# FFN inner product: hi/lo split of the gated activations handed over per column chunk, with the PE, ScalarE and VectorE waits recounted

A Trainium2 kernel in raw Bass, reviewed for correctness before it was run.

## The reference

~~~python
import math
import jax, jax.numpy as jnp
from jax import lax
import numpy as np
D_MODEL = 1024
BATCH = 1
SEQ = 1024
DEPTH = 1
DEC_BATCH = 8
DEC_SEQ = 8
PAST_LEN = 4096
PAGE_SIZE = 128
A_HEADS = 6
A_HEAD_DIM = 64
A_WIDTH = A_HEADS * A_HEAD_DIM
DECAY_LORA = 64
ICLR_LORA = 64
GATE_LORA = 128
A_COLS = 3 * A_WIDTH + DECAY_LORA + ICLR_LORA + GATE_LORA
B_HEADS = 6
B_NOPE_DIM = 64
B_ROPE_DIM = 32
B_V_DIM = 64
B_WIDTH = B_HEADS * B_V_DIM
KV_RANK = 256
ROPE_BASE = 10000.0
B_COLS = B_HEADS * (B_NOPE_DIM + B_ROPE_DIM) + KV_RANK + B_ROPE_DIM
Q_BLOCK = 128
C_GROUPS = 4
C_GROUP_DIM = 64
C_WIDTH = C_GROUPS * C_GROUP_DIM
POOL_WINDOWS = (2, 4, 8, 16)
POOL_PREFIX = 15
IN_COLS = A_COLS + B_COLS + C_WIDTH
D_FF = 2816
CONV_WIDTH = 3
NORM_EPS = 1e-6
GN_EPS = A_HEAD_DIM * 1e-5
kernel_name = 'hymba_rwkv7_mla_pool_convglu_step'
def rmsnorm(x, g):
    xf = x.astype(jnp.float32)
    y = xf * lax.rsqrt(jnp.mean(xf * xf, axis=-1, keepdims=True) + NORM_EPS)
    return (y * g.astype(jnp.float32)).astype(x.dtype)
def rope_tables(pos):
    inv = ROPE_BASE ** (-jnp.arange(0, B_ROPE_DIM, 2, dtype=jnp.float32) / B_ROPE_DIM)
    ang = pos.astype(jnp.float32)[:, None] * inv[None, :]
    return jnp.cos(ang), jnp.sin(ang)
def apply_rope(x, cos, sin):
    xf = x.astype(jnp.float32)
    h = xf.shape[-1] // 2
    x1, x2 = xf[..., :h], xf[..., h:]
    return jnp.concatenate([x1 * cos - x2 * sin, x1 * sin + x2 * cos], axis=-1).astype(x.dtype)
def rwkv7_mix(pa, shift_prev, wkv_prev, p):
    Bn, T, _ = pa.shape
    prev = jnp.concatenate([shift_prev[:, None].astype(pa.dtype), pa[:, :-1]], axis=1)
    s = (pa + (prev - pa) * p['mu_shift']).astype(jnp.float32)
    o1, o2, o3 = A_WIDTH, 2 * A_WIDTH, 3 * A_WIDTH
    o4 = o3 + DECAY_LORA
    o5 = o4 + ICLR_LORA
    r, k, v = s[..., :o1], s[..., o1:o2], s[..., o2:o3]
    wd, ad, gd = s[..., o3:o4], s[..., o4:o5], s[..., o5:]
    w_log = -jax.nn.softplus(-(p['decay_w0'] + jnp.tanh(wd) @ p['decay_w2'])) - 0.5
    decay = jnp.exp(-jnp.exp(w_log))
    a = jax.nn.sigmoid(p['iclr_a0'] + ad @ p['iclr_a2'])
    g = jax.nn.sigmoid(gd) @ p['gate_g2']
    hd = lambda t: t.reshape(Bn, T, A_HEADS, A_HEAD_DIM)
    kk = hd(k * p['k_k'])
    kk = kk * lax.rsqrt(jnp.maximum(jnp.sum(kk * kk, axis=-1, keepdims=True), 1e-24))
    k = k * (1.0 + (a - 1.0) * p['k_a'])
    rh, kh, vh, wh, ah = hd(r), hd(k), hd(v), hd(decay), hd(a)
    xs = tuple(jnp.moveaxis(t, 1, 0) for t in (rh, wh, kh, vh, -kk, kk * ah))
    def step(S, inp):
        r_t, w_t, k_t, v_t, a_t, b_t = inp
        sa = jnp.einsum('bhij,bhj->bhi', S, a_t)
        S = S * w_t[:, :, None, :] + sa[..., None] * b_t[:, :, None, :] + v_t[..., None] * k_t[:, :, None, :]
        return S, jnp.einsum('bhij,bhj->bhi', S, r_t)
    S_T, ys = lax.scan(step, wkv_prev.astype(jnp.float32), xs)
    y = jnp.moveaxis(ys, 0, 1)
    mu = jnp.mean(y, axis=-1, keepdims=True)
    var = jnp.mean(jnp.square(y - mu), axis=-1, keepdims=True)
    y = ((y - mu) * lax.rsqrt(var + GN_EPS)).reshape(Bn, T, A_WIDTH) * p['lnx_w'] + p['lnx_b']
    bonus = (jnp.sum(rh * kh * p['r_k'], axis=-1, keepdims=True) * vh).reshape(Bn, T, A_WIDTH)
    out = (y + bonus) * g
    return out.astype(pa.dtype), pa[:, -1], S_T
def mla_mix(pb, pos, past, p):
    Bn, T, _ = pb.shape
    qn_end = B_HEADS * B_NOPE_DIM
    qr_end = qn_end + B_HEADS * B_ROPE_DIM
    c_end = qr_end + KV_RANK
    q_nope = pb[..., :qn_end].reshape(Bn, T, B_HEADS, B_NOPE_DIM)
    q_rope = pb[..., qn_end:qr_end].reshape(Bn, T, B_HEADS, B_ROPE_DIM)
    ckv = rmsnorm(pb[..., qr_end:c_end], p['kv_norm_g'])
    cos, sin = rope_tables(pos)
    q_rope = apply_rope(q_rope, cos[:, None], sin[:, None])
    kr = apply_rope(pb[..., c_end:], cos, sin)
    q_lat = jnp.einsum('bthd,chd->bthc', q_nope, p['w_uk'])
    scale = (B_NOPE_DIM + B_ROPE_DIM) ** -0.5
    f32 = jnp.float32
    if past is None:
        nb = T // Q_BLOCK
        blocks = lambda t: jnp.moveaxis(t.reshape((Bn, nb, Q_BLOCK) + t.shape[2:]), 1, 0)
        def attend(blk):
            ql, qr, qp = blk
            sc = (jnp.einsum('bqhc,bkc->bhqk', ql, ckv, preferred_element_type=f32)
                  + jnp.einsum('bqhr,bkr->bhqk', qr, kr, preferred_element_type=f32)) * scale
            sc = jnp.where(pos[None, :] <= qp[:, None], sc, -jnp.inf)
            pr = jax.nn.softmax(sc, axis=-1)
            return jnp.einsum('bhqk,bkc->bqhc', pr, ckv.astype(f32))
        o = lax.map(attend, (blocks(q_lat), blocks(q_rope), pos.reshape(nb, Q_BLOCK)))
        o_lat = jnp.moveaxis(o, 0, 1).reshape(Bn, T, B_HEADS, KV_RANK)
    else:
        ckv_past, kr_past = past
        L = ckv_past.shape[1]
        s_past = (jnp.einsum('bqhc,blc->bhql', q_lat, ckv_past, preferred_element_type=f32)
                  + jnp.einsum('bqhr,blr->bhql', q_rope, kr_past, preferred_element_type=f32)) * scale
        s_new = (jnp.einsum('bqhc,bkc->bhqk', q_lat, ckv, preferred_element_type=f32)
                 + jnp.einsum('bqhr,bkr->bhqk', q_rope, kr, preferred_element_type=f32)) * scale
        s_new = jnp.where(pos[None, :] <= pos[:, None], s_new, -jnp.inf)
        pr = jax.nn.softmax(jnp.concatenate([s_past, s_new], axis=-1), axis=-1)
        o_lat = (jnp.einsum('bhql,blc->bqhc', pr[..., :L], ckv_past.astype(f32))
                 + jnp.einsum('bhqk,bkc->bqhc', pr[..., L:], ckv.astype(f32)))
    out = jnp.einsum('bthc,chd->bthd', o_lat, p['w_uv']).reshape(Bn, T, B_WIDTH)
    return out.astype(pb.dtype), ckv, kr
def pool_mix(pc, pool_prev, pos, p):
    Bn, T, _ = pc.shape
    u = jnp.concatenate([pool_prev.astype(pc.dtype), pc], axis=1)
    uf = u.astype(jnp.float32)
    cs = jnp.concatenate([jnp.zeros((Bn, 1, C_WIDTH), jnp.float32), jnp.cumsum(uf, axis=1)], axis=1)
    end = cs[:, POOL_PREFIX + 1:]
    groups = []
    for gi, w in enumerate(POOL_WINDOWS):
        sl = slice(gi * C_GROUP_DIM, (gi + 1) * C_GROUP_DIM)
        start = cs[:, POOL_PREFIX + 1 - w:POOL_PREFIX + 1 - w + T, sl]
        cnt = jnp.minimum(pos + 1, w).astype(jnp.float32)[None, :, None]
        groups.append((end[..., sl] - start) / cnt - uf[:, POOL_PREFIX:, sl])
    d = jnp.stack(groups, axis=2)
    y = jnp.einsum('btgc,gcd->btgd', d, p['pool_w']).reshape(Bn, T, C_WIDTH) * p['pool_scale']
    return y.astype(pc.dtype), u[:, -POOL_PREFIX:]
def conv_ffn(xn, conv_prev, p):
    Bn, T, _ = xn.shape
    h = xn @ p['w_up']
    up, gate = h[..., :D_FF], h[..., D_FF:]
    gx = jnp.concatenate([conv_prev.astype(h.dtype), gate], axis=1)
    gc = p['conv_b'] + p['conv_w'][0] * gx[:, 0:T]
    for j in range(1, CONV_WIDTH):
        gc = gc + p['conv_w'][j] * gx[:, j:j + T]
    hh = jax.nn.silu(gc) * up
    return hh @ p['w_down'], gx[:, T:]
def decoder_layer(x, pos, shift_prev, wkv_prev, pool_prev, conv_prev, mla_past, p):
    xn = rmsnorm(x, p['g_mix'])
    proj = xn @ p['w_in']
    pa = proj[..., :A_COLS]
    pb = proj[..., A_COLS:A_COLS + B_COLS]
    pc = proj[..., A_COLS + B_COLS:]
    ya, shift_new, wkv_new = rwkv7_mix(pa, shift_prev, wkv_prev, p)
    yb, ckv_new, kr_new = mla_mix(pb, pos, mla_past, p)
    yc, pool_new = pool_mix(pc, pool_prev, pos, p)
    x = x + jnp.concatenate([ya, yb, yc], axis=-1) @ p['w_out']
    yf, conv_new = conv_ffn(rmsnorm(x, p['g_ffn']), conv_prev, p)
    x = x + yf
    return x, (ckv_new, kr_new, wkv_new, shift_new, pool_new, conv_new)
def stack_layers(outs, i):
    return jnp.stack([o[i] for o in outs], axis=0)
def setup_inputs(seed: int = 0) -> dict:
    key = jax.random.key(seed)
    ks = jax.random.split(key, 40)
    f32 = jnp.float32
    nrm = lambda k, shape, sc: jax.random.normal(k, shape, f32) * sc
    n_pages = PAST_LEN // PAGE_SIZE
    n_pool = (DEC_BATCH * n_pages * 5) // 4
    page_table = jax.random.permutation(ks[4], n_pool)[:DEC_BATCH * n_pages].reshape(DEC_BATCH, n_pages).astype(jnp.int32)
    return {
        'x_prompt': nrm(ks[0], (BATCH, SEQ, D_MODEL), 1.0),
        'x_sample': nrm(ks[1], (DEC_BATCH, DEC_SEQ, D_MODEL), 1.0),
        'cache_kv_latent': nrm(ks[2], (DEPTH, n_pool, PAGE_SIZE, KV_RANK), 1.0),
        'cache_k_rope': nrm(ks[3], (DEPTH, n_pool, PAGE_SIZE, B_ROPE_DIM), 1.0),
        'page_table': page_table,
        'state_wkv': nrm(ks[5], (DEPTH, DEC_BATCH, A_HEADS, A_HEAD_DIM, A_HEAD_DIM), 0.5),
        'state_shift': nrm(ks[6], (DEPTH, DEC_BATCH, A_COLS), 1.0),
        'state_pool': nrm(ks[7], (DEPTH, DEC_BATCH, POOL_PREFIX, C_WIDTH), 1.0),
        'state_conv': nrm(ks[8], (DEPTH, DEC_BATCH, CONV_WIDTH - 1, D_FF), 1.0),
        'norm_mix_g': 1.0 + nrm(ks[9], (DEPTH, D_MODEL), 0.05),
        'w_in': nrm(ks[10], (DEPTH, D_MODEL, IN_COLS), D_MODEL ** -0.5),
        'mu_shift': jax.random.uniform(ks[11], (DEPTH, A_COLS), f32),
        'decay_w0': -2.0 + nrm(ks[12], (DEPTH, A_WIDTH), 0.5),
        'decay_w2': nrm(ks[13], (DEPTH, DECAY_LORA, A_WIDTH), DECAY_LORA ** -0.5),
        'iclr_a0': nrm(ks[14], (DEPTH, A_WIDTH), 0.1),
        'iclr_a2': nrm(ks[15], (DEPTH, ICLR_LORA, A_WIDTH), ICLR_LORA ** -0.5),
        'gate_g2': nrm(ks[16], (DEPTH, GATE_LORA, A_WIDTH), GATE_LORA ** -0.5),
        'k_k': 0.85 + nrm(ks[17], (DEPTH, A_WIDTH), 0.05),
        'k_a': 1.0 + nrm(ks[18], (DEPTH, A_WIDTH), 0.05),
        'r_k': nrm(ks[19], (DEPTH, A_HEADS, A_HEAD_DIM), 0.1),
        'lnx_w': 1.0 + nrm(ks[20], (DEPTH, A_WIDTH), 0.05),
        'lnx_b': nrm(ks[21], (DEPTH, A_WIDTH), 0.02),
        'kv_norm_g': 1.0 + nrm(ks[22], (DEPTH, KV_RANK), 0.05),
        'w_uk': nrm(ks[23], (DEPTH, KV_RANK, B_HEADS, B_NOPE_DIM), KV_RANK ** -0.5),
        'w_uv': nrm(ks[24], (DEPTH, KV_RANK, B_HEADS, B_V_DIM), KV_RANK ** -0.5),
        'pool_w': nrm(ks[25], (DEPTH, C_GROUPS, C_GROUP_DIM, C_GROUP_DIM), C_GROUP_DIM ** -0.5),
        'pool_scale': 1.0 + nrm(ks[26], (DEPTH, C_WIDTH), 0.1),
        'w_out': nrm(ks[27], (DEPTH, D_MODEL, D_MODEL), D_MODEL ** -0.5),
        'norm_ffn_g': 1.0 + nrm(ks[28], (DEPTH, D_MODEL), 0.05),
        'w_up': nrm(ks[29], (DEPTH, D_MODEL, 2 * D_FF), D_MODEL ** -0.5),
        'conv_w': nrm(ks[30], (DEPTH, CONV_WIDTH, D_FF), CONV_WIDTH ** -0.5),
        'conv_b': nrm(ks[31], (DEPTH, D_FF), 0.02),
        'w_down': nrm(ks[32], (DEPTH, D_FF, D_MODEL), D_FF ** -0.5),
        'norm_final_g': 1.0 + nrm(ks[33], (D_MODEL,), 0.05),
    }
def reference(x_prompt, x_sample, cache_kv_latent, cache_k_rope, page_table, state_wkv, state_shift,
              state_pool, state_conv, norm_mix_g, w_in, mu_shift, decay_w0, decay_w2, iclr_a0, iclr_a2,
              gate_g2, k_k, k_a, r_k, lnx_w, lnx_b, kv_norm_g, w_uk, w_uv, pool_w, pool_scale, w_out,
              norm_ffn_g, w_up, conv_w, conv_b, w_down, norm_final_g):
    Bp, Tp, _ = x_prompt.shape
    Bs, Ts, _ = x_sample.shape
    past_len = page_table.shape[1] * PAGE_SIZE
    pos_p = jnp.arange(Tp, dtype=jnp.int32)
    pos_s = past_len + jnp.arange(Ts, dtype=jnp.int32)
    dt = x_prompt.dtype
    zero_shift = jnp.zeros((Bp, A_COLS), dt)
    zero_wkv = jnp.zeros((Bp, A_HEADS, A_HEAD_DIM, A_HEAD_DIM), jnp.float32)
    zero_pool = jnp.zeros((Bp, POOL_PREFIX, C_WIDTH), dt)
    zero_conv = jnp.zeros((Bp, CONV_WIDTH - 1, D_FF), dt)
    xp, xs = x_prompt, x_sample
    outs_p, outs_s = [], []
    for l in range(DEPTH):
        p = dict(g_mix=norm_mix_g[l], w_in=w_in[l], mu_shift=mu_shift[l], decay_w0=decay_w0[l],
                 decay_w2=decay_w2[l], iclr_a0=iclr_a0[l], iclr_a2=iclr_a2[l], gate_g2=gate_g2[l],
                 k_k=k_k[l], k_a=k_a[l], r_k=r_k[l], lnx_w=lnx_w[l], lnx_b=lnx_b[l],
                 kv_norm_g=kv_norm_g[l], w_uk=w_uk[l], w_uv=w_uv[l], pool_w=pool_w[l],
                 pool_scale=pool_scale[l], w_out=w_out[l], g_ffn=norm_ffn_g[l], w_up=w_up[l],
                 conv_w=conv_w[l], conv_b=conv_b[l], w_down=w_down[l])
        xp, st_p = decoder_layer(xp, pos_p, zero_shift, zero_wkv, zero_pool, zero_conv, None, p)
        ckv_past = cache_kv_latent[l][page_table].reshape(Bs, past_len, KV_RANK)
        kr_past = cache_k_rope[l][page_table].reshape(Bs, past_len, B_ROPE_DIM)
        xs, st_s = decoder_layer(xs, pos_s, state_shift[l], state_wkv[l], state_pool[l], state_conv[l],
                                 (ckv_past, kr_past), p)
        outs_p.append(st_p)
        outs_s.append(st_s)
    y_prompt = rmsnorm(xp, norm_final_g)
    y_sample = rmsnorm(xs, norm_final_g)
    return (y_prompt, y_sample,
            stack_layers(outs_p, 0), stack_layers(outs_p, 1), stack_layers(outs_p, 2),
            stack_layers(outs_p, 3), stack_layers(outs_p, 4), stack_layers(outs_p, 5),
            stack_layers(outs_s, 0), stack_layers(outs_s, 1), stack_layers(outs_s, 2),
            stack_layers(outs_s, 3), stack_layers(outs_s, 4), stack_layers(outs_s, 5))
_drawn_inputs = setup_inputs
def setup_inputs(seed=0):
    import zlib
    import numpy as np
    out = dict(_drawn_inputs(seed))
    spreads = {}
    factors = {'cache_kv_latent': 3.638,
     'cache_k_rope': 6.767,
     'k_k': 3.243,
     'lnx_w': 3.591,
     'lnx_b': 8.0,
     'conv_b': 6.088}
    for name, (base, spread) in spreads.items():
        noise = np.random.default_rng([zlib.crc32(name.encode()), seed]).standard_normal(out[name].shape)
        drawn = base * np.exp(spread * noise) if base else spread * noise
        out[name] = __import__('jax').numpy.asarray(drawn.astype(out[name].dtype))
    for name, factor in factors.items():
        out[name] = (out[name] * factor).astype(out[name].dtype)
    return out
~~~

## The kernel before

This version passed the check below.

Parts that the change does not touch are left out, as marked.

~~~python
from contextlib import ExitStack
import numpy as np
import concourse.bass as bass
from concourse import mybir
ALU = mybir.AluOpType
ACT = mybir.ActivationFunctionType
AX_X = mybir.AxisListType.X
AX_XY = mybir.AxisListType.XY
F32 = mybir.dt.float32
F32R = mybir.dt.float32r
I32 = mybir.dt.int32
P = 128
D = 1024
KD = D // P
SEQ = 1024
NB = 8
TS = 8
NS = NB * TS
T = SEQ + NS
TT = (T + P - 1) // P
TPAD = TT * P
NPAGE = 32
PAGE = 128
NPOOL = 320
H = 6
HD = 64
AW = H * HD
A_COLS = 3 * AW + 256
A_TILES = A_COLS // P
RANK = 256
ROPE = 32
CW = 256
PRE = 15
DFF = 2816
FT = DFF // P
EPS = 1e-6
GN_EPS = HD * 1e-5
SCALE = float(HD + ROPE) ** -0.5
CHUNK = 64
DECAY = -float(np.exp(-0.5))
CH = [(0, 384), (384, 384), (768, 320)]
NEG = -1e30
OUT_SHAPES = [(1, SEQ, D), (NB, TS, D), (1, 1, SEQ, RANK), (1, 1, SEQ, ROPE), (1, 1, H, HD, HD), (1, 1, A_COLS),
              (1, 1, PRE, CW), (1, 1, 2, DFF), (1, NB, TS, RANK), (1, NB, TS, ROPE), (1, NB, H, HD, HD),
              (1, NB, A_COLS), (1, NB, PRE, CW), (1, NB, 2, DFF)]
VEC = {}
# ... lines 47 to 49 left out
NVEC = sum(n for _, n in VEC.values())
CONST = {}
# ... lines 52 to 55 left out
NCONST = sum(n for _, n in CONST.values())
def constants():
# ... lines 58 to 89 left out
    pos = np.concatenate([np.arange(SEQ), NPAGE * PAGE + np.tile(np.arange(TS), NB)]).astype(f)
    inv = (f(10000.0) ** (-np.arange(0, ROPE, 2, dtype=f) / f(ROPE))).astype(f)
    ang = (pos[:, None] * inv[None]).astype(f)
    rope = np.stack([np.tile(np.cos(ang).T, (8, 1)), np.tile(np.sin(ang).T, (8, 1))], 1).astype(f)
# ... lines 94 to 107 left out
def build(nc, I, outs, upto="all"):
# ... lines 109 to 111 left out
    with ctx:
        def sb(name, words, dt=F32, parts=P):
            return ctx.enter_context(nc.sbuf_tensor(name, [parts, words], dt))
        stage_sems = []
        def sem(name):
            stage_sems.append(nc.alloc_semaphore(name))
            return stage_sems[-1]
        YR = 6
        s_po, s_wo, s_co = (nc.alloc_semaphore(n) for n in ("pool_shift_out", "states_out", "history_out"))
        s_nat = nc.alloc_semaphore("rows_out")
        s_y = [nc.alloc_semaphore(f"final_out{i}") for i in range(YR)]
        s_xo = [nc.alloc_semaphore(f"x_spilled{i}") for i in range(3)]
        w_in_sem, s_w, s_wu = ([nc.alloc_semaphore(f"{n}{i}") for i in range(k)]
# ... lines 125 to 129 left out
        banks8 = ctx.enter_context(nc.psum_tensor("bank", [P, 8 * 512], F32))
        PS = [banks8[:, 512 * i:512 * (i + 1)] for i in range(8)]
        R0 = 0
        RA = R0 + KD * T
        RS = RA + KD * T
        RC = RS + A_TILES * TPAD
        RW = RC + (NCONST + 7) // 8 * 8
        RM = RW + 4 * KD * P
        RK_ = RM + 1632
        WORK = 15296
# ... lines 140 to 154 left out
        spill = nc.dram_tensor("residual_spill", (P, KD, T), F32, kind="Internal").ap()
# ... lines 156 to 175 left out
        poolT = piece(2 * 120).rearrange("p (m q) -> p m q", m=2)
        convT = piece(FT * 16).rearrange("p (m q) -> p m q", m=FT)
        stat = piece(32)
        epsc = piece(4)
# ... lines 180 to 200 left out
        XR = A_TILES * TPAD - 3 * D
# ... lines 202 to 204 left out
        STATES_AT = 4
        cw = Carve()
        XS = 4
# ... lines 208 to 224 left out
        with nc.Block() as block:
# ... lines 226 to 237 left out
            def norm_hi(act, i):
                n = rows_of(i)
                act.wait_ge(t_nrm, i + 1)
                for j in range(2):
                    nc.scalar.copy(xn[0][:, 4 * j:4 * j + 4, i * P:i * P + n],
                                   tiled(PS[4 * (i % 2) + 2 + j][:, :], 4)[:, :, 0:n]).then_inc(c_hi, 1)
            def norm_lo(dve, i):
                n = rows_of(i)
                for j in range(2):
                    dve.wait_ge(c_hi, 2 * i + j + 1)
                    at_ = (slice(None), slice(4 * j, 4 * j + 4), slice(i * P, i * P + n))
                    dve.tensor_tensor(xn[1][at_], tiled(PS[4 * (i % 2) + 2 + j][:, :], 4)[:, :, 0:n],
                                      xn[0][at_].bitcast(F32), ALU.subtract).then_inc(c_nrm, 1)
            @block.sync
            def _(sp):
# ... lines 253 to 270 left out
            def _(act):
                act.dma_start(g_rows, I["norm_mix_g"][0, :].partition_broadcast(P)).then_inc(s_g, 16)
                act.wait_ge(s_eps, 1)
                for i in range(TT):
# ... lines 275 to 283 left out
                    if i >= 1:
                        copy_raw(nc.scalar.copy, act, i - 1, 0)
                        norm_hi(act, i - 1)
                copy_raw(nc.scalar.copy, act, TT - 1, 0)
                norm_hi(act, TT - 1)
            @block.gpsimd
# ... lines 290 to 301 left out
            def _(dve):
                def copy_states():
# ... lines 304 to 309 left out
                    dve.tensor_copy(poolT[:, 1], PS[6][:, 342:462]).then_inc(c_st, 1)
                    dve.tensor_copy(convT, PS[7][:, 0:352].rearrange("p (m q) -> p m q", m=FT)).then_inc(c_st, 1)
                dve.memset(epsc[:, 0:1], EPS)
                dve.memset(epsc[:, 1:2], GN_EPS)
# ... lines 314 to 333 left out
            def _(pe):
                def turn_states():
# ... lines 336 to 343 left out
                    for m, n in enumerate((126, 120)):
                        pe.transpose(PS[6][:, 216 + 126 * m:216 + 126 * m + n], plrows[0:n, m * P:(m + 1) * P],
                                     ident[0:n, 0:n])
                    for m in range(FT):
                        last = pe.transpose(PS[7][:, 16 * m:16 * m + 16], cvrows[0:16, m * P:(m + 1) * P],
                                            ident[0:16, 0:16])
# ... lines 350 to 375 left out
        A, B = A_COLS, A_COLS + 864
# ... lines 377 to 386 left out
        LW = PRE + SEQ + NB * (PRE + TS)
        PW = 1 + SEQ + NB * (TS + 1)
# ... lines 389 to 407 left out
        def split_hi(i, m, raw, done, free, per):
            act = nc.scalar
            if i >= 2:
                act.wait_ge(free, per * (i - 1))
            act.copy(wsp[i % 2][0][:, 0:m[0], 0:m[1]], raw[:, 0:m[0], 0:m[1]]).then_inc(done, 1)
        def split_lo(i, m, raw, hi_done, done):
            dve = nc.vector
            dve.wait_ge(hi_done, i + 1)
            dve.tensor_tensor(wsp[i % 2][1][:, 0:m[0], 0:m[1]], raw[:, 0:m[0], 0:m[1]],
                              wsp[i % 2][0][:, 0:m[0], 0:m[1]].bitcast(F32), ALU.subtract).then_inc(done, 1)
        with nc.Block() as block:
            def in_hi(act, i):
# ... lines 420 to 447 left out
            def _(act):
                in_hi(act, 0)
                for i, (cols, (kind, j)) in enumerate(tiles):
# ... lines 451 to 465 left out
                    for c, (t0, n) in enumerate(CH):
# ... lines 467 to 469 left out
                        k = min(n, SEQ - t0)
                        ins = nc.scalar.copy(p_seq[0:m, t0:t0 + k], bank[0:m, 0:k])
                        if c == 2:
                            src = bank[0:m, k:k + NS]
                            if kind in ("rwkv", "pool"):
                                src = src.rearrange("p (b t) -> p b t", b=NB)
                            ins = nc.scalar.copy(s_seq, src)
                        ins.then_inc(proj_cp, 1)
            @block.gpsimd
# ... lines 479 to 489 left out
            def _(dve):
                in_lo(dve, 0)
                in_lo(dve, 1)
                for m in range(A_TILES):
# ... lines 494 to 499 left out
                    s_new = sT[:, m, SEQ:T].rearrange("p (b t) -> p b t", b=NB)
                    dve.tensor_tensor(sT[:, m, 0:SEQ], buf[:, 0:SEQ], p_cur, ALU.subtract).then_inc(diffed, 1)
                    dve.tensor_tensor(s_new, s_all[:, :, 0:TS], s_all[:, :, 1:], ALU.subtract).then_inc(diffed, 1)
                    dve.tensor_copy(shift_out[:, 0:1, m], p_cur[:, SEQ - 1:SEQ])
                    dve.tensor_copy(shift_out[:, 1:9, m], s_all[:, :, TS])
# ... lines 505 to 525 left out
                def differences(m):
                    u = pl[:, m]
                    for r, src in ((0, sumA), (HD, sumB)):
# ... lines 529 to 531 left out
                        for part in range(2):
# ... lines 533 to 535 left out
                            link(dve.scalar_tensor_tensor(out=x, in0=w, scalar=C("inv_w")[rows, m:m + 1], in1=x,
                                                          op0=ALU.mult, op1=ALU.subtract))
                for i in range(A_TILES + 2, len(tiles)):
                    in_lo(dve, i)
# ... lines 540 to 576 left out
        with nc.Block() as block:
# ... lines 578 to 605 left out
            def _(act):
# ... lines 607 to 612 left out
                for q, n in enumerate((30, 120, 120, 99)):
                    dst = po_nat[0:n, q] if q < 3 else sh_nat[0:n, :]
                    nc.scalar.copy(dst, PS[6][0:n, q * P:q * P + P]).then_inc(po_cp, 1)
                for m in range(2):
                    for c, (t0, n) in enumerate(CH):
# ... lines 618 to 620 left out
                for i in range(8):
                    act.wait_ge(v_mm, i + 1)
                    nc.scalar.copy(vnat[:, i], PS[i % 2][:, 0:AW]).then_inc(v_cp, 1)
            @block.gpsimd
            def _(pool):
# ... lines 626 to 725 left out
        NX = NB // 2
        NG = NPAGE // 4
        NPT = NG // 2 + 1
        NL = 6
        EARLY = 2
# ... lines 731 to 741 left out
        s_pg, s_nm, s_ra = (nc.alloc_semaphore("page_table_in"), nc.alloc_semaphore("tables_in"),
                            nc.alloc_semaphore("row_numbers_set"))
        s_k = [[nc.alloc_semaphore(f"rows_in{f}{i}") for i in range(NL)] for f in range(2)]
        s_kr2 = [[nc.alloc_semaphore(f"rope_rows_in{f}{i}") for i in range(NL)] for f in range(2)]
# ... lines 746 to 766 left out
        NQ = len(pairs)
# ... lines 768 to 815 left out
        with nc.Block() as block:
# ... lines 817 to 993 left out
            def _(act):
                def copy_keys(m):
                    for half, b in enumerate(banks_of["keys", m]):
                        act.wait_ge(keys_mm, 2 * m + half + 1)
                        for f in range(2):
                            rows = slice(HD * f, HD * f + HD)
                            nc.scalar.copy(kcat[2 * (m % 2) + f][rows, 512 * half:512 * half + 512],
                                           PS[b][rows, :]).then_inc(keys_cp, 1)
                def weights(it):
# ... lines 1003 to 1016 left out
                for q in range(NQ):
# ... lines 1018 to 1021 left out
                    for n, u in enumerate(units_of[q]):
                        copy_weights(nc.scalar.copy, act, u, 1)
                        if n == 0 and q + 1 < NQ:
                            weights(2 * q + 3)
# ... lines 1026 to 1028 left out
        QN = NX * P
        KB = RANK // 32 + 1
# ... lines 1031 to 1041 left out
        with nc.Block() as block:
# ... lines 1043 to 1089 left out
            def _(act):
                act.wait_ge(wu_t, 4)
                spread_w(nc.scalar.copy, 1).then_inc(wu_cp[1], 1)
                rope_queries(nc.scalar.mul, (0, 1))
                for m in range(3):
# ... lines 1095 to 1100 left out
        KT = 4 * RANK + P
        NK = 3
# ... lines 1103 to 1111 left out
        NSTEP = len(steps)
        LAST = NPT - 1
# ... lines 1114 to 1136 left out
        with nc.Block() as block:
# ... lines 1138 to 1312 left out
            def _(act):
# ... lines 1314 to 1328 left out
                def copy_weights(s):
# ... lines 1330 to 1332 left out
                    if steps[s][1] < LAST:
                        nc.scalar.copy(prT, banks8[:, 4 * 512:6 * 512]).then_inc(dp_cp, 1)
                    else:
                        nc.scalar.copy(prT[0:NS, 0:P], PS[4][0:NS, 0:P]).then_inc(dp_cp, 1)
                def copy_joined(x):
                    act.wait_ge(j_t, x + 1)
                    for k in range(2):
                        ins = nc.scalar.copy(o_t[:, k, x * P:(x + 1) * P], PS[5][:, k * P:(k + 1) * P])
                    ins.then_inc(j_cp, 1)
                for s in range(NSTEP):
# ... lines 1343 to 1352 left out
        AR = cw.take(3 * TT * 2 * P).rearrange("p (m i w t) -> p m i w t", m=3, i=TT, w=2)
# ... lines 1354 to 1574 left out
        NPT_ = TT - 1
# ... lines 1576 to 1605 left out
        ON_DVE = {"NQ", "NN", "MP", "T2", "T4", "T8", "H1", "H2", "H3", "RT", "G", "CH"}
        IN_PLACE = {"CH": "HS", "S": "YV"}
        TWO_BANKS = {"NQ", "NN", "MP", "RT", "G", "HS", "YV"}
# ... lines 1609 to 1836 left out
        def take_act(act, ops):
            for i, what, k in ops:
# ... lines 1839 to 1845 left out
                if what == "S":
                    ins = nc.scalar.copy(AR[:, :, i, 0, HD * k:HD * k + HD],
                                         b[:, 0:3 * HD].rearrange("p (m t) -> p m t", m=3))
                elif what == "AP":
                    ins = nc.scalar.copy(z.wu[:, 3:6], b[:, 0:3 * P].rearrange("p (h w) -> p h w", h=3))
                elif what == "nat" and k:
                    ins = nc.scalar.copy((z.nat_b, z.nat_k, z.nat_v)[k - 1], b[:, 0:AW])
                else:
                    dst = {"nat": z.am[:, :, 0:HD], "MV": z.am[:, :, HD:P], "P2": z.n2, "P4": z.n4, "P8": z.n8t,
                           "YT": z.off, "TT": z.tt}[what]
                    ins = nc.scalar.copy(dst, flat)
                ins.then_inc(rw_act, 1)
        def start_inverse(pool, i):
# ... lines 1859 to 1881 left out
        SL = sT[:, 3:5, 0:768].rearrange("p a (q c) -> p a q c", q=2)
# ... lines 1883 to 1893 left out
        PAIRS = [(what, m) for what in (0, 2, 1, 3, 4) for m in range(3)] + [("states", m) for m in range(3)]
# ... lines 1895 to 1897 left out
        TURN_AT = 2
# ... lines 1899 to 1909 left out
        with nc.Block() as block:
# ... lines 1911 to 2030 left out
            def _(act):
                take_act(act, sample_ops)
                for x in taken_by_act:
# ... lines 2034 to 2036 left out
                    if what == "states":
                        nc.scalar.copy(SL[:, :, :, m * P:(m + 1) * P],
                                       b[:, :].rearrange("p (a q c) -> p a q c", a=2, q=2)).then_inc(sm_act, 1)
                    elif what == "prompt":
                        nc.scalar.copy(hss_out, b[0:HD, 0:AW]).then_inc(sm_act, 1)
                    else:
                        dst = (wt[:, m], ut[:, m], AR[:, m, i8, 0])[what]
                        nc.scalar.copy(dst[:, 0:NS], b[:, 0:NS]).then_inc(sm_act, 1)
        if upto == "recur_s":
            return
# ... lines 2047 to 2053 left out
        NJ = len(jobs)
# ... lines 2055 to 2184 left out
        LO_NOW = 3
# ... lines 2186 to 2188 left out
        sqa, sqb = cw.take(T), cw.take(T)
        R1 = KD * T + (18 * FT + 7) // 8 * 8 + 2 * T
        rstd = sT_[:, R1:R1 + T]
        xn2 = split_pair("normed2T", RA, RS, KD * T, KD)
# ... lines 2193 to 2202 left out
        GROUPS = [4, 4, 4, 4, 4, 2]
        G = max(GROUPS)
        first_of = [sum(GROUPS[:i]) for i in range(len(GROUPS) + 1)]
        stream = []
        for gi, n in enumerate(GROUPS):
            for f in range(first_of[gi], first_of[gi] + n):
                stream.append(("gate", f))
                if f == first_of[gi] and gi:
                    stream += [("down", gi - 1, m) for m in range(KD)]
                stream.append(("up", f))
        LAST = len(stream)
        stream += [("last", i) for i in range(2)]
        NW = len(stream)
        nth = {"gate": 0, "up": 0, "down": 0, "last": 0}
        order = []
        for item in stream:
            order.append(nth[item[0]])
            nth[item[0]] += 1
        S2 = KD * T
        gend = sT_[:, S2:S2 + 18 * FT].rearrange("p (j f) -> p j f", f=FT)
        S2 += (18 * FT + 7) // 8 * 8
        cv, hraw = sT_[:, S2:S2 + T], sT_[:, S2 + T:S2 + 2 * T]
        assert S2 + 2 * T == R1
        h2 = split_pair("inner", RK_, RK_ + G * T, G * T, G)
        cw = Carve(2 * G * T)
        GW = 2 + SEQ + NB * (2 + TS)
        gring = [cw.take(GW) for _ in range(2)]
        wraw = ffn_raw
        SPREAD = (7, 6, 7)
        assert cw.at <= WORK - 3 * KD * P
        w_down = I["w_down"][0].rearrange("(f p) c -> p f c", p=P)
        w_hi, w_lo = sem("w_ffn_hi"), sem("w_ffn_lo")
        f_mm, f_gate, f_conv, f_steps, f_tanh, f_pre, f_st, f_up, f_hh, f_hl, f_dn = (
            sem("ffn_product"), sem("gate_copied"), sem("conv_done"), sem("conv_steps"), sem("silu_tanh"),
            sem("gate_prefix"), sem("gate_history"), sem("up_taken"), sem("inner_hi"), sem("inner_lo"),
            sem("down_added"))
        def rows_w(j):
            return KD if stream[j][0] != "down" else GROUPS[stream[j][1]]
        def slot_of(f):
            gi = max(i for i in range(len(GROUPS)) if first_of[i] <= f)
            return f - first_of[gi]
        def down_after(f):
            gi = max(i for i in range(len(GROUPS)) if first_of[i] <= f)
            return KD * gi
        f_last = first_of[-2]
        DOWN0 = 3 * KD * (len(GROUPS) - 1)
        halves_k = GROUPS[-1]
# ... lines 2250 to 2263 left out
        TILE_AT = {(c, m): 3 * (c - 1) + m // 2 - 1 for c in (1, 2) for m in (2, 4, 6)}
        with nc.Block() as block:
# ... lines 2266 to 2268 left out
            def ffn_hi(act, j):
# ... lines 2270 to 2272 left out
                if j >= LAST:
                    i = j - LAST
                    act.wait_ge(f_mm, 3 * (LAST - 1 + i))
                    nc.scalar.copy(wl[i][0], wl_raw[j % 3]).then_inc(w_hi, 1)
                    return
                split_hi(j, (rows_w(j), P), wraw[j % 3], w_hi, f_mm, 3)
            def ffn_lo(dve, j):
                if j >= LAST:
                    i = j - LAST
                    dve.wait_ge(w_hi, j + 1)
                    dve.tensor_tensor(wl[i][1], wl_raw[j % 3], wl[i][0].bitcast(F32), ALU.subtract).then_inc(w_lo, 1)
                    return
                split_lo(j, (rows_w(j), P), wraw[j % 3], w_hi, w_lo)
            @block.sync
            def _(sp):
# ... lines 2288 to 2294 left out
                for j, item in enumerate(stream):
# ... lines 2296 to 2299 left out
                    if item[0] == "last":
# ... lines 2301 to 2303 left out
                        continue
                    if item[0] == "down":
                        f0 = first_of[item[1]]
                        src = w_down[:, f0:f0 + rows_w(j), item[2] * P:(item[2] + 1) * P]
                    else:
# ... lines 2309 to 2328 left out
            def _(pe):
# ... lines 2330 to 2341 left out
                pe.wait_ge(w_lo, 1)
                for c, (t0, n) in enumerate(CH):
                    pe.wait_ge(op_cp, 3 * (KD - 1) + c)
                    for k in range(KD):
                        pe.wait_ge(n_hi, 3 * k + c + 1)
                        pe.matmul(PS[c][:, 0:n], wsp[0][0][:, k], xn2[0][:, k, t0:t0 + n], start=(k == 0), stop=False)
                        pe.matmul(PS[c][:, 0:n], wsp[0][1][:, k], xn2[0][:, k, t0:t0 + n], start=False, stop=False)
                for k in range(KD):
                    for c, (t0, n) in enumerate(CH):
                        pe.wait_ge(n_lo, 3 * k + c + 1)
                        last = pe.matmul(PS[c][:, 0:n], wsp[0][0][:, k], xn2[1][:, k, t0:t0 + n], start=False,
                                         stop=(k == KD - 1))
                        if k == KD - 1:
                            last.then_inc(f_mm, 1)
                def sums():
                    for c, (t0, n) in enumerate(CH):
                        pe.wait_ge(n_acc, 3 * (KD - 1) + c + 1)
                        pe.matmul(PS[7][32 * c:32 * c + 32, 0:n], ones[:, 0:32], sqa[:, t0:t0 + n], start=True,
                                  stop=True, skip_group_check=True).then_inc(n_mm, 1)
                def spread(c):
                    t0, n = CH[c]
                    pe.wait_ge(n_ri, 2)
                    if c == 2:
                        pe.wait_ge(n_cp, 1)
                    pe.matmul(PS[SPREAD[c]][:, 0:n], ones[32 * c:32 * c + 1, :], inv_rms[32 * c:32 * c + 1, 0:n],
                              start=True, stop=True).then_inc(n_sp, 1)
                sums()
                for j, item in enumerate(stream[:LAST]):
                    if j == 0:
                        continue
                    pe.wait_ge(w_lo, j + 1)
                    if item[0] == "down":
                        pe.wait_ge(f_hl, first_of[item[1] + 1])
                    x = h2 if item[0] == "down" else xn2
                    for c, (t0, n) in enumerate(CH):
                        g = 3 * j + c
                        if j == 1 and c == 0:
                            pe.wait_ge(op_cp, 3 * KD)
                        if j == 2 and c < 2:
                            pe.wait_ge(n_cp, 2 + c)
                        if g >= 8:
                            pj, pc = divmod(g - 8, 3)
                            done = {"gate": f_gate, "up": f_up, "down": f_dn}[stream[pj][0]]
                            pe.wait_ge(done, 3 * order[pj] + pc + 1)
                        for k in range(rows_w(j)):
                            last = product(pe, PS[g % 8][:, 0:n], [w[:, k] for w in wsp[j % 2]],
                                           [v[:, k, t0:t0 + n] for v in x], k == 0, k == rows_w(j) - 1)
                        last.then_inc(f_mm, 1)
                        if j == 1 and c == 1:
                            spread(0)
                            spread(1)
                        if j == 1 and c == 2:
                            spread(2)
                def turn_history():
                    pe.wait_ge(f_st, FT)
                    flat = gend.rearrange("p j f -> p (j f)")
                    for q, (a, n) in enumerate(((0, 44), (44, P), (44 + P, P), (44 + 2 * P, 96))):
                        last = pe.transpose(PS[7][0:n, q * P:(q + 1) * P], flat[:, a:a + n], ident)
                    last.then_inc(g_t, 1)
                def turn_rows(i):
                    n = rows_of(i)
                    pe.wait_ge(f_dn, DOWN0 + KD * (i // 3 + 1))
                    if i == 1:
                        pe.wait_ge(g_cp, 1)
                    if i >= 2:
                        pe.wait_ge(e_y, 2 * (i - 1))
                    for k in range(KD):
                        last = pe.transpose(PS[4 + 2 * (i % 2) + k // 4][0:n, (k % 4) * P:(k % 4 + 1) * P],
                                            xT[:, k, i * P:i * P + n], ident)
                    last.then_inc(e_t, 1)
                pe.wait_ge(f_hl, FT)
                for c, (t0, n) in enumerate(CH):
                    for m in range(KD):
                        g = KD * c + m
                        if c == 0:
                            pe.wait_ge(w_lo, LAST + m // 4 + 1)
                        if g >= 4:
                            pe.wait_ge(f_dn, DOWN0 + g - 3)
                        cols = slice((m % 4) * P, (m % 4 + 1) * P)
                        for k in range(halves_k):
                            last = product(pe, PS[g % 4][:, 0:n], [w[:, k, cols] for w in wl[m // 4]],
                                           [v[:, k, t0:t0 + n] for v in h2], k == 0, k == halves_k - 1)
                        last.then_inc(f_mm, 1)
                        if (c, m) == (1, 1):
                            turn_history()
                        if (c, m) in TILE_AT:
                            turn_rows(TILE_AT[c, m])
                for i in range(6, TT):
                    turn_rows(i)
            @block.gpsimd
            def _(pool):
                for c in range(3):
                    pool.wait_ge(n_sq, c + 1)
                    pool.sem_inc(n_acc, 1)
                for m in range(1, KD):
                    for c, (t0, n) in enumerate(CH):
                        pool.wait_ge(n_sq, 3 * m + c + 1)
                        nc.gpsimd.tensor_tensor(sqa[:, t0:t0 + n], sqa[:, t0:t0 + n], sqb[:, t0:t0 + n], ALU.add
                                                ).then_inc(n_acc, 1)
                pool.wait_ge(n_sp, 3)
                for j in range(2):
                    ins = nc.gpsimd.memset(gring[j][:, 0:2], 0.0)
                ins.then_inc(f_pre, 1)
                for f in range(FT):
                    if f >= 2:
                        pool.wait_ge(f_conv, f - 1)
                    nc.gpsimd.tensor_copy(seg(gring[f % 2], 2)[1][:, :, 0:2],
                                          convT[:, f].rearrange("p (b t) -> p b t", b=NB)).then_inc(f_pre, 1)
                    pool.wait_ge(f_gate, 3 * f + 3)
                    p_seq, s_seq = seg(gring[f % 2], 2)
                    nc.gpsimd.tensor_copy(gend[:, 0:2, f], p_seq[:, SEQ - 2:SEQ])
                    nc.gpsimd.tensor_copy(gend[:, 2:18, f].rearrange("p (b t) -> p b t", b=NB),
                                          s_seq[:, :, TS:TS + 2]).then_inc(f_st, 1)
            @block.scalar
            def _(act):
                def gate(j, f):
                    act.wait_ge(f_conv, f + 1)
                    if f >= 1:
                        act.wait_ge(f_hl, f)
                    nc.scalar.activation(hraw, cv, ACT.Tanh, scale=0.5).then_inc(f_tanh, 1)
                out_hi(act, 0)
                for c, k in parts:
                    t0, n = CH[c]
                    nc.scalar.copy(mx2[0][:, k, t0:t0 + n], mixT[:, k, t0:t0 + n]).then_inc(x_hi, 1)
                out_hi(act, 1)
                act.wait_ge(x_lo, KD * 3)
                for m in range(KD):
                    for c, (t0, n) in enumerate(CH):
                        act.wait_ge(op_cp, 3 * m + c + 1)
                        if m >= 2:
                            act.wait_ge(n_acc, 3 * (m - 1) + c + 1)
                        dst = sqa if m == 0 else sqb
                        nc.scalar.activation(dst[:, t0:t0 + n], xT[:, m, t0:t0 + n], ACT.Square).then_inc(n_sq, 1)
                        nc.scalar.activation(xn2[0][:, m, t0:t0 + n], xT[:, m, t0:t0 + n], ACT.Copy,
                                             scale=vec("norm_ffn_g", m)).then_inc(n_hi, 1)
                    if m + 2 < KD:
                        out_hi(act, m + 2)
                    else:
                        ffn_hi(act, m + 2 - KD)
                ffn_hi(act, 2)
                act.wait_ge(n_mm, 3)
                for rows, cols in rms_parts:
                    nc.scalar.activation(inv_rms[rows, cols], PS[7][rows, cols], ACT.Sqrt, scale=1.0 / D,
                                         bias=epsc[rows, 0:1]).then_inc(n_rt, 1)
                for c, (t0, n) in enumerate(CH):
                    act.wait_ge(n_sp, c + 1)
                    nc.scalar.copy(rstd[:, t0:t0 + n], PS[SPREAD[c]][:, 0:n]).then_inc(n_cp, 1)
                ffn_hi(act, 3)
                for j, item in enumerate(stream[:LAST]):
                    if item[0] == "gate":
                        gate(j, item[1])
                    elif item[0] == "up":
                        f = item[1]
                        act.wait_ge(f_up, 3 * f + 3)
                        if down_after(f):
                            act.wait_ge(f_dn, 3 * down_after(f))
                        nc.scalar.copy(h2[0][:, slot_of(f)], hraw).then_inc(f_hh, 1)
                    if 2 <= j < NW - 2:
                        ffn_hi(act, j + 2)
                def squares(i):
                    n = rows_of(i)
                    act.wait_ge(e_t, i + 1)
                    for j in range(2):
                        k = 2 * i + j
                        if k >= 1:
                            act.wait_ge(e_sq, k)
                        nc.scalar.activation(junk[0:n, :], PS[4 + 2 * (i % 2) + j][0:n, :], ACT.Square,
                                             accum_out=fs[0:n, i, j:j + 1]).then_inc(e_sq, 1)
                for i in range(TT):
                    n = rows_of(i)
                    squares(i)
                    act.wait_ge(e_sum, i + 1)
                    nc.scalar.activation(fs[0:n, i, 3:4], fs[0:n, i, 2:3], ACT.Sqrt, scale=1.0 / D,
                                         bias=epsc[0:n, 0:1]).then_inc(e_rt, 1)
            @block.vector
            def _(dve):
                link = chain(dve, f_steps)
                def take_gate(j, f):
                    if f >= 2:
                        dve.wait_ge(f_st, f - 1)
                    p_seq, s_seq = seg(gring[f % 2], 2)
                    for c, (t0, n) in enumerate(CH):
                        g = 3 * j + c
                        dve.wait_ge(f_mm, g + 1)
                        k = min(n, SEQ - t0)
                        ins = dve.tensor_tensor(p_seq[:, t0:t0 + k], PS[g % 8][:, 0:k], rstd[:, t0:t0 + k], ALU.mult)
                        if c == 2:
                            by_seq = [x.rearrange("p (b t) -> p b t", b=NB)
                                      for x in (PS[g % 8][:, k:k + NS], rstd[:, SEQ:T])]
                            ins = dve.tensor_tensor(s_seq[:, :, 2:], by_seq[0], by_seq[1], ALU.mult)
                        ins.then_inc(f_gate, 1)
                def conv(f):
                    p_all = gring[f % 2][:, 0:2 + SEQ]
                    s_all = seg(gring[f % 2], 2)[1]
                    cv_s = cv[:, SEQ:T].rearrange("p (b t) -> p b t", b=NB)
                    dve.wait_ge(f_gate, 3 * f + 3)
                    dve.wait_ge(f_pre, f + 2)
                    for t in range(3):
                        w = vec("conv_w", t * FT + f)
                        if t == 0:
                            dve.tensor_scalar(cv[:, 0:SEQ], p_all[:, 0:SEQ], w, vec("conv_b", f), ALU.mult, ALU.add)
                            link(dve.tensor_scalar(cv_s, s_all[:, :, 0:TS], w, vec("conv_b", f), ALU.mult, ALU.add))
                        else:
                            dve.scalar_tensor_tensor(out=cv[:, 0:SEQ], in0=p_all[:, t:t + SEQ], scalar=w,
                                                     in1=cv[:, 0:SEQ], op0=ALU.mult, op1=ALU.add)
                            ins = dve.scalar_tensor_tensor(out=cv_s, in0=s_all[:, :, t:t + TS], scalar=w, in1=cv_s,
                                                           op0=ALU.mult, op1=ALU.add)
                            if t == 1:
                                link(ins)
                            else:
                                ins.then_inc(f_conv, 1)
                def inner(j, f):
                    dve.wait_ge(f_tanh, f + 1)
                    link(dve.scalar_tensor_tensor(out=hraw, in0=hraw, scalar=1.0, in1=cv, op0=ALU.add,
                                                  op1=ALU.mult))
                    link(dve.tensor_tensor(hraw, hraw, rstd, ALU.mult))
                    for c, (t0, n) in enumerate(CH):
                        g = 3 * j + c
                        dve.wait_ge(f_mm, g + 1)
                        dve.scalar_tensor_tensor(out=hraw[:, t0:t0 + n], in0=PS[g % 8][:, 0:n], scalar=0.5,
                                                 in1=hraw[:, t0:t0 + n], op0=ALU.mult, op1=ALU.mult
                                                 ).then_inc(f_up, 1)
                    dve.wait_ge(f_hh, f + 1)
                    dve.tensor_tensor(h2[1][:, slot_of(f)], hraw, h2[0][:, slot_of(f)].bitcast(F32), ALU.subtract
                                      ).then_inc(f_hl, 1)
                def scaled_lo(m):
                    for c, (t0, n) in enumerate(CH):
                        dve.wait_ge(n_hi, 3 * m + c + 1)
                        dve.scalar_tensor_tensor(out=xn2[1][:, m, t0:t0 + n], in0=xT[:, m, t0:t0 + n],
                                                 scalar=vec("norm_ffn_g", m),
                                                 in1=xn2[0][:, m, t0:t0 + n].bitcast(F32), op0=ALU.mult,
                                                 op1=ALU.subtract).then_inc(n_lo, 1)
                split_lo(0, (KD, P), w_out_raw[0], ow_hi, ow_lo)
                for j, (c, k) in enumerate(parts):
                    t0, n = CH[c]
                    dve.wait_ge(x_hi, j + 1)
                    dve.tensor_tensor(mx2[1][:, k, t0:t0 + n], mixT[:, k, t0:t0 + n],
                                      mx2[0][:, k, t0:t0 + n].bitcast(F32), ALU.subtract).then_inc(x_lo, 1)
                split_lo(1, (KD, P), w_out_raw[1], ow_hi, ow_lo)
                for m in range(KD):
                    for c, (t0, n) in enumerate(CH):
                        g = 3 * m + c
                        dve.wait_ge(op_mm, g + 1)
                        dve.tensor_tensor(xT[:, m, t0:t0 + n], PS[g % 5][:, 0:n], xT[:, m, t0:t0 + n], ALU.add
                                          ).then_inc(op_cp, 1)
                    if m + 2 < KD:
                        split_lo(m + 2, (KD, P), w_out_raw[m % 2], ow_hi, ow_lo)
                    if m == KD - 2:
                        ffn_lo(dve, 0)
                    if 1 <= m <= LO_NOW:
                        scaled_lo(m - 1)
                for m in range(LO_NOW, KD):
                    scaled_lo(m)
                ffn_lo(dve, 1)
                ffn_lo(dve, 2)
                for j, (rows, cols) in enumerate(rms_parts):
# ... lines 2598 to 2656 left out
def kernel(**inputs):
# ... lines 2658 to 2663 left out
    for name, a in {**inputs, **constants()}.items():
        a = _np.ascontiguousarray(a)
        arrays[f"in_{name}_dram"] = a
        args[name] = nc.dram_tensor(f"in_{name}_dram", a.shape, _mybir.dt.from_np(a.dtype), kind="ExternalInput").ap()
    outs = [nc.dram_tensor(f"out_{i}_dram", shape, _mybir.dt.float32, kind="ExternalOutput").ap()
# ... lines 2669 to 2673 left out
~~~

## The change

The gated inner activations used to be copied to `h2[0]` and reduced to their residue in `h2[1]` as one full-width step per feature tile, so the down products waited for all 1088 columns. The change does both steps per chunk of `CH`, with one increment of `f_hh` and `f_hl` per chunk. ScalarE can then copy a chunk while VectorE multiplies the next, and PE's `f_hl` wait for a down product asks only for its own columns. The last group's products can start earlier, with an explicit wait for the PSUM banks that the last `up` product still occupies.

~~~diff
--- before.py
+++ after.py
@@ -2369,13 +2369,13 @@
                 for j, item in enumerate(stream[:LAST]):
                     if j == 0:
                         continue
                     pe.wait_ge(w_lo, j + 1)
-                    if item[0] == "down":
-                        pe.wait_ge(f_hl, first_of[item[1] + 1])
                     x = h2 if item[0] == "down" else xn2
                     for c, (t0, n) in enumerate(CH):
                         g = 3 * j + c
+                        if item[0] == "down":
+                            pe.wait_ge(f_hl, 3 * first_of[item[1] + 1] - 2 + c)
                         if j == 1 and c == 0:
                             pe.wait_ge(op_cp, 3 * KD)
                         if j == 2 and c < 2:
                             pe.wait_ge(n_cp, 2 + c)
@@ -2408,14 +2408,16 @@
                     for k in range(KD):
                         last = pe.transpose(PS[4 + 2 * (i % 2) + k // 4][0:n, (k % 4) * P:(k % 4 + 1) * P],
                                             xT[:, k, i * P:i * P + n], ident)
                     last.then_inc(e_t, 1)
-                pe.wait_ge(f_hl, FT)
                 for c, (t0, n) in enumerate(CH):
+                    pe.wait_ge(f_hl, 3 * FT - 2 + c)
                     for m in range(KD):
                         g = KD * c + m
                         if c == 0:
                             pe.wait_ge(w_lo, LAST + m // 4 + 1)
+                        if g == 1:
+                            pe.wait_ge(f_up, 3 * FT)
                         if g >= 4:
                             pe.wait_ge(f_dn, DOWN0 + g - 3)
                         cols = slice((m % 4) * P, (m % 4 + 1) * P)
                         for k in range(halves_k):
@@ -2456,9 +2458,9 @@
             def _(act):
                 def gate(j, f):
                     act.wait_ge(f_conv, f + 1)
                     if f >= 1:
-                        act.wait_ge(f_hl, f)
+                        act.wait_ge(f_hl, 3 * f)
                     nc.scalar.activation(hraw, cv, ACT.Tanh, scale=0.5).then_inc(f_tanh, 1)
                 out_hi(act, 0)
                 for c, k in parts:
                     t0, n = CH[c]
@@ -2491,12 +2493,13 @@
                     if item[0] == "gate":
                         gate(j, item[1])
                     elif item[0] == "up":
                         f = item[1]
-                        act.wait_ge(f_up, 3 * f + 3)
                         if down_after(f):
                             act.wait_ge(f_dn, 3 * down_after(f))
-                        nc.scalar.copy(h2[0][:, slot_of(f)], hraw).then_inc(f_hh, 1)
+                        for c, (t0, n) in enumerate(CH):
+                            act.wait_ge(f_up, 3 * f + c + 1)
+                            nc.scalar.copy(h2[0][:, slot_of(f), t0:t0 + n], hraw[:, t0:t0 + n]).then_inc(f_hh, 1)
                     if 2 <= j < NW - 2:
                         ffn_hi(act, j + 2)
                 def squares(i):
                     n = rows_of(i)
@@ -2554,17 +2557,24 @@
                     dve.wait_ge(f_tanh, f + 1)
                     link(dve.scalar_tensor_tensor(out=hraw, in0=hraw, scalar=1.0, in1=cv, op0=ALU.add,
                                                   op1=ALU.mult))
                     link(dve.tensor_tensor(hraw, hraw, rstd, ALU.mult))
+                    def residue(c):
+                        t0, n = CH[c]
+                        dve.wait_ge(f_hh, 3 * f + c + 1)
+                        dve.tensor_tensor(h2[1][:, slot_of(f), t0:t0 + n], hraw[:, t0:t0 + n],
+                                          h2[0][:, slot_of(f), t0:t0 + n].bitcast(F32), ALU.subtract
+                                          ).then_inc(f_hl, 1)
                     for c, (t0, n) in enumerate(CH):
                         g = 3 * j + c
                         dve.wait_ge(f_mm, g + 1)
                         dve.scalar_tensor_tensor(out=hraw[:, t0:t0 + n], in0=PS[g % 8][:, 0:n], scalar=0.5,
                                                  in1=hraw[:, t0:t0 + n], op0=ALU.mult, op1=ALU.mult
                                                  ).then_inc(f_up, 1)
-                    dve.wait_ge(f_hh, f + 1)
-                    dve.tensor_tensor(h2[1][:, slot_of(f)], hraw, h2[0][:, slot_of(f)].bitcast(F32), ALU.subtract
-                                      ).then_inc(f_hl, 1)
+                        if c == 1:
+                            residue(0)
+                    residue(1)
+                    residue(2)
                 def scaled_lo(m):
                     for c, (t0, n) in enumerate(CH):
                         dve.wait_ge(n_hi, 3 * m + c + 1)
                         dve.scalar_tensor_tensor(out=xn2[1][:, m, t0:t0 + n], in0=xT[:, m, t0:t0 + n],
~~~

## The check

The check is the build for the chip, then a run in the instruction-level simulator with its race detector on. The run must end, and the outputs must be finite and agree with the reference within bounds. The ways it can end:

A. it passes
B. a data race: two accesses to the same memory (SBUF, PSUM or DRAM) that nothing orders, a PSUM bank conflict among them
C. a semaphore race: a wait that different increments can meet, or an increment or clear that is not ordered with a wait and can change what the wait sees
D. deadlock or hang: instructions wait on each other for ever, whether the build finds the cycle, the simulator stops, or the run times out
E. NaN or inf turns up in an output or on the way
F. wrong values: finite, but they differ from the reference by more than the check allows
G. a read of memory that was never written or still holds another tile's data, or an access out of bounds
H. the build refuses the kernel: no space, an operand or instruction that the hardware rules do not allow, or a check of the builder such as low-precision accumulation
I. the chip stops the program with an error

## The review, before the run

**Counts.** `f_up`, `f_hh` and `f_hl` now each rise by 3 per feature tile, to 66 for `FT` = 22.
- ScalarE copies chunk c at `f_up >= 3*f+c+1`. VectorE takes the residue at `f_hh >= 3*f+c+1`. Both match the c-th increment.
- The down wait `3 * first_of[item[1] + 1] - 2 + c` is 3·(last f of the group)+c+1, exactly that tile's chunk c. For group 0 it gives 10, 11, 12.
- The final wait `3 * FT - 2 + c` gives 64, 65, 66.
- The tanh guard `act.wait_ge(f_hl, 3 * f)` means every residue of tile f-1 is done.
- Each of these semaphores has one incrementing engine, in order.
- No old-scale wait remains in the lines shown. A stale one in omitted code would be the main unseen risk.

**`hraw`.** Tanh writes all of it, VectorE rewrites it through `link`, then each chunk is multiplied and signals `f_up`. ScalarE reads chunk 0 while VectorE may write chunk 1, but the column ranges 0–383, 384–767 and 768–1087 are disjoint. `residue(c)` reads what VectorE wrote itself. The chain `f_up` → ScalarE copy → `f_hh` orders that read after the write. The next tanh waits for all three residues.

**`h2` slots.** ScalarE still waits `f_dn >= 3 * down_after(f)` before its first copy, so the earlier group's products have been read and added. VectorE writes `h2[1]` only after `f_hh`, so it inherits that order. PE reads only `t0:t0+n` of each slot. When it starts chunk 0 of the last group while chunks 1 and 2 are still being written, the bytes are disjoint. Earlier tiles of the group are complete, since `f_hl` rises in order.

**PSUM at the hand-over (least trusted place).** The old full wait on `f_hl` also protected the banks reused by the final products, which start without an `f_dn` wait for g < 4. `LAST` is 44 + 40 = 84, so the stream's products are numbered 0–251.
- Item 83 (`up` 21) uses 249, 250 and 251: banks 1, 2 and 3.
- Item 82 (`gate` 21) ends at 248: bank 0.
- Final g = 0 writes bank 0. `f_hl >= 64` implies tanh 21, which implies `conv(21)`, which waited `f_gate >= 66`. Bank 0 has therefore been read.
- Final g = 1, 2 and 3 write banks 1–3. The new `if g == 1: pe.wait_ge(f_up, 3 * FT)` covers all three `up` chunks.
- Within the stream, the `g >= 8` wait on product g-8 is unchanged and covers the chunks that now start earlier.

**Deadlock.** VectorE now waits for `f_hh` of chunk 0 before taking chunk 2 of the `up` product. ScalarE reaches that copy after `ffn_hi(act, j+1)`, which needs `f_mm >= 3*j`, only the products before item j; for j = 1 it has also passed `ffn_hi(act, 3)`, which needs item 1's own products, and those have no `g >= 8` wait. PE's chunk 2 of item j needs bank 3j+2-8 = 3(j-2), chunk 0 of item j-2, already taken. ScalarE's third copy waits for VectorE's third multiply, which waits only for the first copy and PE. No cycle. Moving the `f_dn` wait ahead of `f_up` adds none, because VectorE handles the down items that raise `f_dn` that far before it reaches `inner(f)`. The `f_up >= 66` wait on PE needs only products already issued.

**Final weights.** `wl` conversion still waits `f_mm >= 3 * (LAST - 1 + i)`, and PE waits on `w_lo` before using either half. The second half is converted after the last copies, and nothing in those copies needs final products.

**Shapes and names.** `h2[0][:, slot, t0:t0+n].bitcast(F32)` has the form already used for `xn2`. `residue` takes its own `c`, `t0` and `n`, so the enclosing loop variables are not disturbed. The three chunks cover 384+384+320 = 1088 = `T`, so no column is left unwritten.

**Numerics.** The operations are elementwise and merely cut by column. The float32r rounding and the residue are the same per element.

Chances: A 92%, B 3%, C 1%, D 2%, E 0.3%, F 0.7%, G 0.3%, H 0.5%, I 0.2%.

Forecast: A.

## The result

The version passed the check. It also gave the right result on a Trainium2 chip.

## An earlier try

An earlier version of this change failed with a data race:

~~~text
PsumBankConflict: PSUM bank conflict (core 0): PE WRITE(bank) and the earlier DVE READ(bank) both use PSUM bank 3, partitions 0-31, and nothing orders them: the earlier instruction is DVE instruction #1710 and engine PE is only synchronized with DVE instructions through #1709. Two engines may not access one 2048-byte PSUM bank within the same 32-partition quadrant at the same time, reads included and whether or not their bytes overlap (here partitions 0-127 on DVE and 0-127 on PE): the bank is one single-ported RAM per partition and the hardware does not arbitrate. On trn2 the NEFF runs to completion and NRT reports TRAINIUM_NC_ERROR_TYPE_PSUM_COLLISION (NRT_EXEC_COMPLETED_WITH_ERR, code 1004), a colliding read can return corrupted data and a colliding Activation or DVE write is mostly dropped; measured for every pairing of a PE write, an Activation read or write and a DVE read or write in one block, clean across quadrants and across banks. Order the two with a semaphore wait, or put them on different banks. (neuron-cc's scheduler fences such pairs, in a pass concourse does not run; Tile serializes the accesses to each PSUM bank.)
[cut]
~~~

From that version to this one:

~~~diff
--- before.py
+++ after.py
@@ -2409,18 +2409,20 @@
                         last = pe.transpose(PS[4 + 2 * (i % 2) + k // 4][0:n, (k % 4) * P:(k % 4 + 1) * P],
                                             xT[:, k, i * P:i * P + n], ident)
                     last.then_inc(e_t, 1)
                 for c, (t0, n) in enumerate(CH):
                     pe.wait_ge(f_hl, 3 * FT - 2 + c)
                     for m in range(KD):
                         g = KD * c + m
                         if c == 0:
                             pe.wait_ge(w_lo, LAST + m // 4 + 1)
+                        if g == 1:
+                            pe.wait_ge(f_up, 3 * FT)
                         if g >= 4:
                             pe.wait_ge(f_dn, DOWN0 + g - 3)
                         cols = slice((m % 4) * P, (m % 4 + 1) * P)
                         for k in range(halves_k):
                             last = product(pe, PS[g % 4][:, 0:n], [w[:, k, cols] for w in wl[m // 4]],
                                            [v[:, k, t0:t0 + n] for v in h2], k == 0, k == halves_k - 1)
                         last.then_inc(f_mm, 1)
                         if (c, m) == (1, 1):
                             turn_history()
~~~

## Which parts matter

Each of these was run through the same check:

- the change without its part at lines 2412 to 2418 (from `pe.wait_ge(f_hl, FT)`) of the kernel before: failed with a data race ("PsumBankConflict: PSUM bank conflict (core 0): DVE READ(bank) and the earlier PE WRITE(bank) both use PSUM bank 1, partitions 0-31, and nothing orders them: the earlier instruction is PE instruction #12227 and engine DVE is only synchronized with PE instructions through #12167. Two engines may not access one 2048-byte PSUM bank within the same 32-partition quadrant at the same time, reads included and whether or not their bytes overlap (here partitions 0-127 on PE and 0-127 on DVE): the bank is one single-ported RAM per partition and the hardware does no")
- the change without its part at lines 2495 to 2498 (from `act.wait_ge(f_up, 3 * f + 3)`) of the kernel before: deadlocked ("DeadlockException: Deadlock detected! / simulate(): machine quiescent with 26 timeline(s) still parked — deadlock: /   core 0 I-13053: parked on SemWait { wait: SyncWait { sync_type: semaphore, id: 136, ant_name: Some("w_ffn_lo"), wait_mode: sem_ge_imm, wait_value: Some(5), wait_reg: None }, receive_overhead_ns: 0 }")
- the change without its part at lines 2558 to 2566 (from `for c, (t0, n) in enumerate(CH):`) of the kernel before: failed with a data race ("RaceCondition: Single-core race (core 0) / READ(rwkv_streamsT_51) without proper synchronization with prior op WRITE(rwkv_streamsT_51) which is DVE instruction #1129, but this READ is only synchronized with DVE instructions through #1128. / Prior Instruction I-20308 : DVE TensorScalarPtr wait:S[ffn_product]>=5 out=[dt.float32@rwkv_streamsT_51_set+10576:[[12672, 128], [1, 384]]] in=[dt.float32@bank_set+2048:[[4096, 128], [1, 384]], 0.5, dt.float32@rwkv_streamsT_51_set+10576:[[12672, 128], [1, 384]]] op0=AluOpType.mult reverse0=False op1=AluOpType.mult rev")

## Why

**PSUM banks at the hand-over to the last group.** The stream has 84 items, so its products are 0 to 251. The last `up` item uses products 249, 250 and 251, which lie in banks 1, 2 and 3. The final products start again at `PS[g % 4]` and have no `f_dn` wait for g < 4.

The old wait for the whole of `f_hl` also covered the reads of those banks. The new `3 * FT - 2 + c` is 64 at c = 0, which promises only `residue(0)` of tile 21. In VectorE's order that residue follows the multiplies of chunks 0 and 1 (banks 1 and 2) and precedes the multiply of chunk 2 (bank 3).

The earlier try shows the consequence: PE's write and VectorE's read of bank 3 were unordered, with PE one VectorE instruction short. That fits `residue(0)` as the last ordered instruction and the third multiply as the next. `if g == 1: pe.wait_ge(f_up, 3 * FT)` supplies the missing order. By the code only g = 3 needs it; placing it at g = 3 was not run.

Bank 0 was last read for `gate` 21, and `conv` had waited for `f_gate` 66 before tanh 21.

**A wait left in the old units.** With `pe.wait_ge(f_hl, FT)` restored, the value 22 is met at chunk 0 of tile 7 (3·7 + 1). The part left out in that run also holds the new `f_up` wait, so PE had neither. The final products could then start before VectorE had read the last `up` product. The run reported a VectorE read of bank 1 after a PE write.

The numbers fit final g = 1 overtaking product 249. From 12167 to 12227 is 60, which is 24 + 24 for products 250 and 251 plus 6 + 6 for final g = 0 and g = 1. This assumes that `product` issues three matmuls per k, as the written-out first product does; its body is not shown.

**ScalarE's copies by chunk.** On ScalarE the old order is the wait for `f_up` 3f+3, then one copy that raises `f_hh`. On VectorE the order is two multiplies, then the `f_hh` wait in `residue(0)`, then the third multiply. With the old ScalarE part, at f = 0 ScalarE waits for `f_up` 3 while VectorE waits for `f_hh` 1 with `f_up` at 2.

That run deadlocked. Its printed line, a wait for `w_ffn_lo` 5, fits PE at j = 4, though the engine is not printed: ScalarE never reaches the `ffn_hi(act, j + 2)` of j = 2. The chunked copy, waiting for `3 * f + c + 1`, breaks the cycle.

**VectorE's residues by chunk.** With the old VectorE part, the full-width residue waits for `f_hh` 1, which ScalarE now gives after chunk 0 alone. The prior write in the report waits for `ffn_product` 5, so g = 4, chunk 1 of tile 0. Its offset 10576 is `hraw` at 10192 plus 384.

The reader was ordered only up to the instruction before, which is the chunk 0 multiply. The reader's engine is not printed; the residue fits. In the version that passes, `dve.wait_ge(f_hh, 3 * f + c + 1)` sends each residue through ScalarE's copy of the same chunk. Running on the same engine would not be enough: the Trainium skill's VectorE page measures stale same-engine reads without a semaphore.

**Counts that no run took out.** The tanh guard `3 * f` and the down wait `3 * first_of[item[1] + 1] - 2 + c` follow from three increments per tile. At the old values neither wait would by itself promise that the earlier residues had read `hraw` before tanh overwrites it, or that the group's `h2` is complete before PE reads it. Other waits may still cover both: tanh also waits for `f_conv`, and `conv(f)` must follow `inner(f - 1)` on VectorE because both use `cv`; PE also waits for `w_lo`, whose weights ScalarE converts after the group's last copies. Neither old value was run.

The evidence does not settle how much time the change saves, nor whether the earlier try had further conflicts behind the cut report.

## On a chip

The chip run gave the right result, so values are not left open there; neither result shown says how much time is gained. One clean run would not by itself prove the bank order: the Trainium skill's PSUM page reports wrong data near the edge of a collision even without the error being raised. The ordering rests on the code's waits and the simulator's race detector.

## The review in hindsight

The forecast was right. The deciding step was "The old full wait on `f_hl` also protected the banks reused by the final products", followed by numbering products 249 to 251 onto banks 1, 2 and 3. That is the place where the earlier try failed, and the review tied it to the added `f_up` wait.

Two other steps match the runs with a part left out. "The chain `f_up` → ScalarE copy → `f_hh` orders that read after the write" names what was lost when the full-width residue was kept. The deadlock paragraph noticed that VectorE now waits for `f_hh` of chunk 0 before taking chunk 2, which is the link that closes the cycle when ScalarE keeps its old wait.

The review could have gone one step further. `f_hl >= 64` already orders banks 1 and 2, so bank 3 alone depended on the new wait. This does not affect its conclusion.

## What to carry to other kernels

When a completion signal is split into chunks, list everything the old whole signal ordered, including the release of PSUM banks that later code reuses without a wait of its own. Number the last products before the boundary and the first after it, and find for each shared bank the wait that covers its last read. Recount every wait on the semaphore in the new units, and change all engines of the hand-over together: an engine left at whole-tile granularity can deadlock the others, or be released after one chunk and read the rest too early.
